# A change to a kernel

A Trainium2 kernel in raw Bass. Each change is traced through the code before it is run; then its result is given, and at the end why.

## The inputs

From the reference program:

~~~python
D_MODEL = 2048
BATCH = 1
SEQ = 256
DEPTH = 1
HEAD_DIM = 64
N_HEADS_SWA = 16
N_KV_SWA = 2
N_HEADS_FOX = 16
WINDOW = 128
BLOCK = 128
D_FF = 5632
CONV_WIDTH = 3
EPS = 1e-6
D_SWA = N_HEADS_SWA * HEAD_DIM
D_KV_SWA = N_KV_SWA * HEAD_DIM
D_FOX = N_HEADS_FOX * HEAD_DIM
D_MIX = D_SWA + D_FOX
D_IN = D_SWA + 2 * D_KV_SWA + 3 * D_FOX + N_HEADS_FOX
CTX_LEN = 256
GRID_W = 64
N_Q_HEADS = D_MODEL // (2 * HEAD_DIM)
N_KV_HEADS = N_Q_HEADS // 4
ATTN_WIDTH = N_Q_HEADS * HEAD_DIM
KV_WIDTH = N_KV_HEADS * HEAD_DIM
POOL_WINDOWS = (2, 4, 8, 16)
POOL_GROUPS = len(POOL_WINDOWS)
POOL_WIDTH = D_MODEL - ATTN_WIDTH
POOL_GROUP_DIM = POOL_WIDTH // POOL_GROUPS
MIX_WIDTH = ATTN_WIDTH + POOL_WIDTH
IN_WIDTH = ATTN_WIDTH + 2 * KV_WIDTH + POOL_WIDTH
D_FF_2 = 4 * D_MODEL
ROPE_BASE = 10000.0
N_MOD = 6
NEG_INF = -1e30
_drawn_inputs = setup_inputs
def setup_inputs(seed=0):
    out = dict(first_inputs(seed))
    for name, value in second_inputs(seed + 1).items():
        if name != "x":
            out[name + "_2"] = value
    return out
def setup_inputs(seed=0):
    import zlib
    import numpy as np
    out = dict(_drawn_inputs(seed))
    spreads = {}
    factors = {'conv_b': 3.515,
     'ctx_2': 6.005,
     'norm_attn_w_2': 8.0,
     'norm_mlp_w_2': 8.0,
     'b_ada_2': 2.928,
     'attn_sink_2': 8.0,
     'pool_scale_2': 4.858,
     'final_norm_w_2': 2.91}
    for name, (base, spread) in spreads.items():
        noise = np.random.default_rng([zlib.crc32(name.encode()), seed]).standard_normal(out[name].shape)
        drawn = base * np.exp(spread * noise) if base else spread * noise
        out[name] = __import__('jax').numpy.asarray(drawn.astype(out[name].dtype))
    for name, factor in factors.items():
        out[name] = (out[name] * factor).astype(out[name].dtype)
    return out
~~~

## The kernel

This version passes the check below. Parts that the changes do not touch are left out, as marked.

~~~python
from contextlib import ExitStack
import numpy as np
import concourse.bass as bass
from concourse import mybir
F32 = mybir.dt.float32
F32R = mybir.dt.float32r
ALU = mybir.AluOpType
ACT = mybir.ActivationFunctionType
AX_X = mybir.AxisListType.X
P = 128
TOK = 256
NB = TOK // P
D = 2048
KT = D // P
# ... lines 15 to 17 left out
N = 512
# ... lines 19 to 32 left out
FF2 = 8192
GROUPS2 = 4
WINDOWS = (2, 4, 8, 16)
# ... lines 36 to 42 stand in the diff
NEG = -1e30
C_ID, C_QS, C_TRI, C_ONE, C_ALI, C_CAU, C_MASK, C_COS, C_SIN, C_END = 0, 128, 136, 264, 392, 776, 1160, 2184, 2312, 2440
SLOPES = 2.0 ** (-8.0 * np.arange(1, HEADS + 1) / HEADS)
PV = DH + 1
BIG = 3e38
PHASES = [("in1", 9, 4), ("out1", 4, 4), ("up1a", 8, 4), ("down1a", 4, 4), ("up1b", 8, 4), ("down1b", 4, 4),
          ("up1c", 6, 4), ("down1c", 4, 3), ("in2", 5, 4), ("out2", 4, 4), ("mlp2", 32, 4)]
FIRST_LOAD, FIRST_EVAC = {}, {}
_l = _e = 0
for _name, _n, _per in PHASES:
    FIRST_LOAD[_name], FIRST_EVAC[_name] = _l, _e
# ... lines 54 to 58 left out
def constants():
# ... lines 60 to 83 left out
    for g, w in enumerate(WINDOWS):
        lo, hi = np.clip(q - w // 2, 0, TOK), np.clip(q - w // 2 + w, 0, TOK)
        pool[:, g, :] = ((s >= lo) & (s < hi)) / (hi - lo).astype(np.float32) - (s == q)
    return t, np.ascontiguousarray(pool.reshape(NB, P, len(WINDOWS) * TOK).transpose(1, 0, 2))
def build(nc, a):
    ctx = ExitStack()
# ... lines 90 to 95 left out
    KB_ = 1024
# ... lines 97 to 120 left out
    h_hi = place("h_hi", [P, KT, TOK], "h", dt=F32R)
    h_lo = place("h_lo", [P, KT, TOK], "h", 16 * KB_, F32R)
# ... lines 123 to 162 left out
    cx = p2[:, :, N:]
    final_row = place("final_row", [P, D], "ada")
    junk = place("junk", [P, N], "tmp", 8 * KB_)
    stage = place("stage", [P, 7, P], "y", 4 * KB_)
    consts = small("consts", [P, P + 8])
    ident, qscale = consts[:, 0:P], consts[:, P:P + 8]
    select = nc.alloc_sbuf_tensor_at("select", [P, HEADS], F32R, offset=small_at[0])
    small_at[0] += 64
    gains = small("gains", [P, 120])
    premix = small("premix", [P, KT])
# ... lines 173 to 175 left out
    silu = small("silu", [P, 2, KT])
    comb = small("comb", [P, KT])
    combc = small("combc", [P, KT])
# ... lines 179 to 182 left out
    dots = small("dots", [P, 2, NB, 4])
    sums = small("sums", [P, 4])
    unused = small("unused", [P, 1])
    rstd = small("rstd", [P, 4])
    rstdx = small("rstdx", [P, NB])
    rstdc = small("rstdc", [P, NB])
    sq = small("sq", [P, NB, 4])
    sqc = small("sqc", [P, NB, 4])
# ... lines 191 to 201 left out
    grow = small("grow", [16, P])
    G = ctx.enter_context(nc.psum_tensor("G", [P, 4, N], F32))
    T = ctx.enter_context(nc.psum_tensor("T", [P, 4, N], F32))
    def sem(name):
        return ctx.enter_context(nc.semaphore(name))
    x_in = [sem(f"x_in{g}") for g in range(4)]
    pre_in, pre_turned, pre_ready, pre_hi = sem("pre_in"), sem("pre_turned"), sem("pre_ready"), sem("pre_hi")
    table_in, vec_in, vec2_in, misc_in = sem("table_in"), sem("vec_in"), sem("vec2_in"), sem("misc_in")
    raw_full = [sem(f"raw_full{i}") for i in range(8)]
    hi_ready, lo_ready, step_done = sem("hi_ready"), sem("lo_ready"), sem("step_done")
    bank_evac = sem("bank_evac")
    turned, up_read = sem("turned"), sem("up_read")
    base_ready, tap1, gelu_done, conv_used, a_first, a_ready = (
        sem("base_ready"), sem("tap1"), sem("gelu_done"), sem("conv_used"), sem("a_first"), sem("a_ready"))
    vec_turned, vec2_turned, cols_ready, cols2_ready, silu_e = (
        sem("vec_turned"), sem("vec2_turned"), sem("cols_ready"), sem("cols2_ready"), sem("silu_e"))
    ada_full = [sem("ada_full0"), sem("ada_full1")]
    ada_used, ada_summed, ada_col, ada_zero = sem("ada_used"), sem("ada_summed"), sem("ada_col"), sem("ada_zero")
    squared, mean_ready, root_ready, rstd_ready = sem("squared"), sem("mean_ready"), sem("root_ready"), sem("rstd_ready")
    xn_act, xn_dve, prep_turned, tmp_act, tmp_dve, prep_hi, h_ready = (
# ... lines 222 to 229 stand in the diff
        sem("z_ready"), sem("e_ready"), sem("e1_ready"), sem("l_ready"), sem("lf_ready"), sem("c_done"), sem("c_ready"))
    qk_turned, qk_act, qk_dve = sem("qk_turned"), sem("qk_act"), sem("qk_dve")
    s_ready, es_in, masked, es_ready, p_ready, pt_turned, pt_act, pt_dve, pt_used, o_evac = (
        sem("s_ready"), sem("es_in"), sem("masked"), sem("es_ready"), sem("p_ready"), sem("pt_turned"),
        sem("pt_act"), sem("pt_dve"), sem("pt_used"), sem("o_evac"))
    dup_ready, rope_done, pooled_mm, pooled_ev = (
        sem("dup_ready"), sem("rope_done"), sem("pooled_mm"), sem("pooled_ev"))
    g_turned, g_copied, g_stored = sem("g_turned"), sem("g_copied"), sem("g_stored")
    out_ready, out_act, out_stored = sem("out_ready"), sem("out_act"), sem("out_stored")
    row_summed, row_added = sem("row_summed"), sem("row_added")
# ... lines 240 to 245 left out
    w_up2, w_down2 = tiles(a["w_mlp_up_2"][0]), tiles(a["w_mlp_down_2"][0])
    w_ada = tiles(a["w_ada_2"][0])
    def tokens(t):
# ... lines 249 to 259 stand in the diff
        return T[:, q % 4, :]
    def split_tmp(q):
        return conv[:, 2 * (q % 2):2 * (q % 2) + 2, :].rearrange("p a b -> p (a b)")
# ... lines 263 to 276 left out
    def _(sp):
# ... lines 278 to 344 left out
    def _(pool):
# ... lines 346 to 356 left out
        for k in range(3):
            pool.dma_start(stage[0:CTS, 1 + k, :], a["conv_w"][0, k].rearrange("(t p) -> t p", p=P)).then_inc(vec2_in, 16)
        pool.dma_start(stage[0:CTS, 4, :], a["conv_b"][0].rearrange("(t p) -> t p", p=P)).then_inc(vec2_in, 16)
        pool.dma_start(stage[0:96, 5, :], a["b_ada_2"][0].rearrange("(t p) -> t p", p=P)).then_inc(vec2_in, 16)
        pool.memset(ada_acc[:], 0.0).then_inc(ada_zero, 1)
        pool.wait_ge(x_in[3], 16)
        def ada(run):
            q, first, count = ADA_RUNS[run]
            part, n = ADA_ORDER[q][0], ADA_BASE[run]
            def tile(t, half, wait):
                if wait is not None:
                    pool.wait_ge(ada_used, wait)
                pool.dma_start(ada_tiles(run)[:, half, :],
                               w_ada[:, bass.ds(t + first // 2, 1), part * D + half * ADA_HALF:part * D + (half + 1) * ADA_HALF]
                               .rearrange("p a n -> p (a n)")).then_inc(ada_full[half], 16)
            if run == 0:
                tile(0, 0, None)
                tile(0, 1, None)
                with pool.Fori(1, count // 2) as t:
                    tile(t, 0, t * 2 - 1)
                    tile(t, 1, t * 2)
            else:
                with pool.Fori(0, count // 2) as t:
                    tile(t, 0, t * 2 + (n - 1))
                    tile(t, 1, t * 2 + n)
        def load_row(src):
            pool.dma_start(row[:], src.broadcast_to([P, D])).then_inc(row_full, 16)
        ada(0)
        pool.wait_ge(squared, SQUARED["in1"])
        pool.wait_ge(h_ready, PREP["in1"] + UNITS)
        pool.memset(vx1[:], 1.0).then_inc(v_ones, 1)
        pool.wait_ge(bank_evac, FIRST_EVAC["out1"])
        pool.dma_start(tab1[:], a["table"][:, C_TRI:C_MASK]).then_inc(tab1_in, 16)
# ... lines 390 to 393 left out
        ada(1)
        pool.wait_ge(o_evac, 16)
        pool.wait_ge(squared, SQUARED["out1b"])
        load_row(a["post_mix_g"])
# ... lines 398 to 417 stand in the diff
        pool.dma_start(tab2[:], a["table"][:, C_MASK:C_END]).then_inc(tab2_in, 16)
        pool.wait_ge(bank_evac, FIRST_EVAC["in2"] + 6)
        pool.memset(vx2[:], 1.0).then_inc(v_ones, 1)
        pool.wait_ge(bank_evac, FIRST_EVAC["out2"])
        pool.dma_start(pool_a[:], a["pool_table"].rearrange("p b (g t) -> p b g t", g=4)).then_inc(pool_in, 16)
        pool.dma_start(pool_w[:], a["pool_w_2"][0].rearrange("g (c p) d -> p g c d", p=P)).then_inc(pool_in, 16)
# ... lines 424 to 427 left out
        pool.dma_start(final_row[:], a["final_norm_w_2"].rearrange("(a n) -> a n", a=1).broadcast_to([P, D])).then_inc(final_in, 16)
        pool.memset(ada_acc5[:], 0.0).then_inc(y_zero, 1)
        pool.wait_ge(bank_evac, FIRST_EVAC["mlp2"])
        load_row(a["b_ada_2"][:, 5 * D:6 * D])
        pool.wait_ge(prep_turned, PREP["up2"] + UNITS)
# ... lines 433 to 435 left out
    def _(act):
        act.dma_start(consts[:], a["table"][:, C_ID:C_TRI]).then_inc(table_in, 16)
        act.dma_start(stage[0:KT, 6, :], a["pre_mix_g"][0].rearrange("(t p) -> t p", p=P)).then_inc(pre_in, 16)
        taken = [0]
        def square(src, total, out=junk):
            if taken[0]:
                act.wait_ge(squared, taken[0])
            act.activation(out[:], src, ACT.Square, accum_out=total).then_inc(squared, 1)
            taken[0] += 1
        def squares(g, src, out=junk, sums=sq):
            for b in range(NB):
                square(src(b), sums[:, b, g:g + 1], out)
        def root(name, at=0):
            act.wait_ge(mean_ready, STAT[name] + 1)
            act.activation(ssq[:, 4 + at:4 + at + NB], ssq[:, at:at + NB], ACT.Sqrt).then_inc(root_ready, 1)
        def sqrt_table():
            act.activation(unused[:], ones_col[:], ACT.Sqrt)
        def scale_rows(src, dst, r):
            def scale(q):
                cols = slice(q * UCOLS, q * UCOLS + UCOLS)
                act.activation(dst[:, 0, cols], src[:, 0, cols], ACT.Copy, scale=r(q)).then_inc(xn_act, 1)
            return scale
        def high(name, q, gain, hi, k0=0):
            act.wait_ge(prep_turned, PREP[name] + q + 1)
            if gain is None:
                ins = act.activation(pair_of(hi, q), bank(q), ACT.Copy)
            else:
                for j in range(2):
                    k = 2 * q + j
                    ins = act.activation(hi[:, k, :], bank(q)[:, TOK * j:TOK * j + TOK], ACT.Copy,
                                         scale=gain[:, k - k0:k - k0 + 1])
            ins.then_inc(prep_hi, 1)
        def high_shifted(name, q, gain, shift, hi):
# ... lines 469 to 477 left out
            act.activation(pair_of(hi, q), split_tmp(q), ACT.Copy).then_inc(prep_hi, 1)
        def hi(s, d=0):
            act.wait_ge(raw_full[s % 8], 32 * (s // 8 + 1) + d * 4)
            if s >= 4:
                act.wait_ge(step_done, s - 3 + d)
            act.activation(w_hi[:, s % 4], raw[:, s % 8],
                           ACT.Copy).then_inc(hi_ready, 1)
        def his(s, n, d=0):
            for k in range(n):
                if s + k < STEPS:
                    hi(s + k, d)
        def body(s, d=0, post=None, n=8):
            his(s + 3, 3, d)
            if post:
                post[0]()
            his(s + 6, 1, d)
            if post:
                post[1]()
            his(s + 7, n - 4, d)
        def evac(dst, parity, func=ACT.Copy, width=N, s=None, d=0, scaled=False):
            act.wait_ge(step_done, s + d)
# ... lines 499 to 534 stand in the diff
                body(s0 + 8 * c, i * 16)
                in1_evac(c, i)
        body(s0 + 64)
        evac(lambda b: p1[:, b, 8 * N:W_IN1], 0, width=W_IN1 - 8 * N, s=s0 + 72, scaled=True)
        act.wait_ge(bank_evac, FIRST_EVAC["out1"])
# ... lines 540 to 543 left out
        act.activation(lf[:], z[:], ACT.Exp, scale=-1.0).then_inc(e_ready, 1)
# ... lines 545 to 558 left out
        def exps1(j):
# ... lines 560 to 566 left out
            if j < 8:
                act.wait_ge(es_in, j + 1)
                act.activation(es[:, j % 4, :], es[:, j % 4, :], ACT.Exp).then_inc(es_ready, 1)
# ... lines 570 to 582 left out
        s0 = 2 * FIRST_LOAD["out1"]
        scale = scale_rows(o1, o1, lambda q: rstd[:, q // 4 * NB:q // 4 * NB + 1])
        root("out1a")
        act.wait_ge(rstd_ready, STAT["out1a"] + 1)
# ... lines 587 to 593 left out
        act.wait_ge(rstd_ready, STAT["out1b"] + 1)
# ... lines 595 to 614 left out
        square(G[:, 3, :], sq[:, 1, 3:4])
        root("y1")
        def new_squares(name):
            def take(g):
                act.wait_ge(x_new, X_NEW[name] + g + 1 if name != "up1" else X_NEW[name] + 2 * g + 2)
                squares(g, lambda b: x[:, b, g * N:g * N + N])
            return take
# ... lines 622 to 646 stand in the diff
            evac(lambda b: u_buf[:, b, :], c % 2, func, s=e, d=d, scaled=func == ACT.Copy)
        def post1(u, tile, du=0, dt=0):
            def taps():
                act.wait_ge(turned, u + 1 + du)
                if u >= 1:
                    act.wait_ge(conv_used, u + du)
                for j in range(CK):
                    t = (tile + j) if j < 2 else (CT1 + tile + j - 2)
                    ins = act.activation(conv[:, j, :], tt(0)[:, j, :], ACT.Identity,
                                         scale=convw[:, 2, bass.ds(t + dt, 1)], bias=convw[:, 3, bass.ds(t + dt, 1)])
                ins.then_inc(base_ready, 1)
            def gelu():
# ... lines 659 to 678 stand in the diff
            if g == "a":
                for g4 in range(4):
                    new_squares("up1")(g4)
                    if g4 < 3:
                        hi(s0 + 8 + g4)
                root("up1")
                act.wait_ge(rstd_ready, STAT["up1"] + 1)
# ... lines 686 to 688 left out
            body(s0 + 8, 0, post1(u0, tile))
            up_evac(1, s0 + 16, 0, ACT.Copy)
            with act.Fori(0, n // 2 - 1) as i:
                for c in range(2):
                    body(s0 + 16 + 8 * c, i * 16, post1(u0 + 1 + c, tile + 2 + 2 * c, i * 2, i * 4))
                    up_evac(c, s0 + 24 + 8 * c, i * 16, ACT.Copy)
            tile += 2 * n
# ... lines 696 to 702 stand in the diff
        square(u_buf[:, 0, :], dots[:, 0, 0, 3:4])
        act.wait_ge(bank_evac, FIRST_EVAC["in2"])
        square(y[:, 1, 3 * N:4 * N], sq[:, 1, 3:4])
        act.wait_ge(crossed, 5)
        square(u_buf[:, 1, :], dots[:, 0, 1, 3:4])
        root("y2")
        root("in2")
        scale = scale_rows(x, y, lambda q: rstdx[:, 0:1])
        act.wait_ge(rstd_ready, STAT["in2"] + 1)
# ... lines 712 to 715 left out
        s0 = 2 * FIRST_LOAD["in2"]
# ... lines 717 to 723 left out
        for k, col in enumerate((0, N, K2, U2, U2 + N)):
# ... lines 725 to 733 left out
            if k == 2:
                evac(lambda b: c2[:, b, :], 1, s=s0 + 8 * k + 8)
                act.wait_ge(bank_evac, FIRST_EVAC["in2"] + 8)
# ... lines 737 to 771 left out
        s0 = 2 * FIRST_LOAD["out2"]
# ... lines 773 to 790 left out
        s0, u0 = 2 * FIRST_LOAD["mlp2"], UP0["mlp2"]
# ... lines 792 to 797 left out
        def group2(s, u, d, du, begun=False, last=False):
# ... lines 799 to 808 left out
        group2(s0, u0, 0, 0, begun=True)
# ... lines 810 to 822 left out
    def _(dve):
# ... lines 824 to 828 left out
        def lo(s, d=0):
            if s >= STEPS:
                return
            dve.wait_ge(hi_ready, s + 1 + d)
            dve.tensor_tensor(w_lo[:, s % 4], raw[:, s % 8],
                              w_hi[:, s % 4].bitcast(F32), ALU.subtract).then_inc(lo_ready, 1)
        def los(s, n, d=0):
            for k in range(n):
                lo(s + k, d)
        def ada_op(run, k, d=0, dt=0):
            q, first, _ = ADA_RUNS[run]
# ... lines 840 to 859 left out
        def root(name, dst, width=D, at=0, parts=slice(0, 4), keep=None, sums=sq, meanwhile=None):
            k, cols = STAT[name], slice(at, at + NB)
            dve.wait_ge(squared, SQUARED[name])
            raw_sums = ssq[:, cols] if keep is None else keep
            link(dve.tensor_reduce(raw_sums, sums[:, :, parts], AX_X, ALU.add))
            dve.tensor_scalar(ssq[:, cols], raw_sums, 1.0 / width, EPS, ALU.mult, ALU.add).then_inc(mean_ready, 1)
            if meanwhile is not None:
                meanwhile()
            dve.wait_ge(root_ready, k + 1)
            dve.reciprocal(dst, ssq[:, 4 + at:4 + at + NB]).then_inc(rstd_ready, 1)
            dve.wait_ge(rstd_ready, k + 1)
        def scale_rows(src, dst, r, blocks=(1,)):
            def scale(q):
                cols = slice(q * UCOLS, q * UCOLS + UCOLS)
                for b in blocks:
                    ins = dve.tensor_scalar(dst[:, b, cols], src[:, b, cols], r(q, b), None, ALU.mult)
                ins.then_inc(xn_dve, 1)
            return scale
        def low(name, q, gain, hi, lo_out, k0=0):
            dve.wait_ge(prep_hi, PREP[name] + q + 1)
            if gain is None:
                ins = dve.tensor_tensor(pair_of(lo_out, q), bank(q), pair_of(hi, q).bitcast(F32), ALU.subtract)
            else:
                for j in range(2):
                    k = 2 * q + j
                    ins = dve.scalar_tensor_tensor(out=lo_out[:, k, :], in0=bank(q)[:, TOK * j:TOK * j + TOK],
                                                   scalar=gain[:, k - k0:k - k0 + 1], in1=hi[:, k, :].bitcast(F32),
                                                   op0=ALU.mult, op1=ALU.subtract)
            ins.then_inc(h_ready, 1)
        def low_shifted(name, q, hi, lo_out):
            dve.wait_ge(prep_hi, PREP[name] + q + 1)
            dve.tensor_tensor(pair_of(lo_out, q), split_tmp(q), pair_of(hi, q).bitcast(F32), ALU.subtract).then_inc(h_ready, 1)
        dve.memset(ones_col[:], 1.0)
# ... lines 893 to 912 stand in the diff
            link(dve.tensor_scalar(flat, flat, 1.0, None, ALU.add))
            link(dve.reciprocal(flat, flat))
            link(dve.tensor_tensor(flat, flat, gains[:, 0:32], ALU.mult))
        def in1_tile(k, i=0):
            half = k % 2
            dve.wait_ge(ada_full[half], 16 + i * 32 + 16 * (k // 2))
            for c in range(2):
                ins = dve.scalar_tensor_tensor(out=ada_acc[:, c, half, :], in0=ada_w[:, half, :],
                                               scalar=silu[:, c, bass.ds(i * 2 + k // 2, 1)],
# ... lines 922 to 933 stand in the diff
                if k % 2 == 1:
                    in1_tile(2 + k // 2, i)
        los(s0 + 67, 4)
        in1_tile(30)
        los(s0 + 71, 4)
        dve.wait_ge(vec2_turned, 1)
        dve.tensor_copy(convw[:].rearrange("p a b -> p (a b)"), T[:, 1, 0:4 * CTS])
        dve.tensor_copy(bada[:], T[:, 2, 0:96]).then_inc(cols2_ready, 1)
        dve.wait_ge(cols2_ready, 1)
        dve.memset(lf48[:], 0.0)
        dve.wait_ge(bank_evac, FIRST_EVAC["out1"])
# ... lines 945 to 1019 left out
        for j in range(HEADS):
# ... lines 1021 to 1023 left out
            dve.tensor_copy(pt1[:, (2 * j + 1) % 4, :], T[:, 1, 0:3 * P]).then_inc(pt_dve, 1)
# ... lines 1025 to 1033 left out
        scale = scale_rows(o1, o1, lambda q, b: rstd[:, q // 4 * NB + b:q // 4 * NB + b + 1])
# ... lines 1035 to 1039 left out
        s0 = 2 * FIRST_LOAD["out1"]
# ... lines 1041 to 1049 left out
        low("out1", 6, gains[:, GRP:], h_hi, h_lo)
        low("out1", 7, gains[:, GRP:], h_hi, h_lo)
        lo(s0 + 5)
        def weighed(c, b):
            dve.tensor_tensor(y[:, b, c * N:c * N + N], G[:, 2 * (c % 2) + b, :], row[:, c * N:c * N + N],
                              ALU.mult).then_inc(bank_evac, 1)
        tile = 0
# ... lines 1057 to 1063 stand in the diff
                dve.wait_ge(row_full, 16)
            if c < 3:
                dve.wait_ge(squared, SQUARED["out1b"] + 2 * c + 2)
                for b in range(NB):
                    weighed(c, b)
        dve.wait_ge(squared, SQUARED["y1"] - 1)
        weighed(3, 0)
        dve.wait_ge(x_again, 16)
        root("y1", rstd[:, 0:NB], meanwhile=lambda: weighed(3, 1))
        dve.wait_ge(bank_evac, FIRST_EVAC["up1a"])
        def residual(q, z=None):
            cols = slice(q * UCOLS, q * UCOLS + UCOLS)
            for b in range(NB):
                src = y[:, b, cols] if z is None else z(b)
                ins = dve.scalar_tensor_tensor(out=x[:, b, cols], in0=src, scalar=rstd[:, b:b + 1], in1=x[:, b, cols],
                                               op0=ALU.mult, op1=ALU.add)
            ins.then_inc(x_new, 1)
        def begin(s, rows, low):
            rows(0)
            rows(1)
            rows(2)
            low(0)
# ... lines 1086 to 1105 stand in the diff
            adas = list(adas)
            for k in range(k0, n):
                lo(s + 3 + k, d)
                if post and k == 2:
                    post[0]()
                elif post and k == 3:
                    post[1]()
                elif not post or k >= 4:
                    left = n - k if not post else n - max(k, 4)
                    for _ in range(-(-len(adas) // left)):
                        ada_op(*adas.pop(0))
        def post1(u, tile, a_tile, du=0, dt=0):
            def taps():
                dve.wait_ge(base_ready, u + 1 + du)
                for tap in (1, 0):
                    k = 2 - tap
                    for j in range(CK):
                        t = (tile + j) if j < 2 else (CT1 + tile + j - 2)
                        ins = dve.scalar_tensor_tensor(out=conv[:, j, k:TOK], in0=tt(0)[:, j, 0:TOK - k],
                                                       scalar=convw[:, tap, bass.ds(t + dt, 1)], in1=conv[:, j, k:TOK],
                                                       op0=ALU.mult, op1=ALU.add)
                    if tap:
                        ins.then_inc(tap1, 1)
                        dve.wait_ge(tap1, u + 1 + du)
                ins.then_inc(up_read, 1)
            def product():
                hi, lo_ = (t[:, bass.ds(a_tile + dt, 2), :] for t in (a_hi, a_lo))
                dve.wait_ge(gelu_done, u + 1 + du)
                dve.tensor_tensor(prod[:], conv[:, 0:2, :], conv[:, 2:4, :], ALU.mult).then_inc(conv_used, 1)
                dve.wait_ge(conv_used, u + 1 + du)
                dve.tensor_copy(hi, prod[:]).then_inc(a_first, 1)
                dve.wait_ge(a_first, u + 1 + du)
                dve.tensor_tensor(lo_, prod[:], hi.bitcast(F32), ALU.subtract).then_inc(a_ready, 1)
            return taps, product
        def down_evac(c, e, d=0):
            dve.wait_ge(step_done, e + d)
            for b in range(NB):
                dve.tensor_tensor(y[:, b, c * N:c * N + N], y[:, b, c * N:c * N + N], G[:, 2 * (c % 2) + b, :],
                                  ALU.add).then_inc(bank_evac, 1)
# ... lines 1145 to 1151 stand in the diff
            dve.wait_ge(crossed, c + 1)
            for b in range(NB):
                cross(c, b, y[:, b, cols])
        def cross(c, b, z):
# ... lines 1156 to 1178 stand in the diff
                root("up1", rstdx[:], keep=xx[:])
                link(dve.tensor_scalar(xx[:], xx[:], D * EPS, None, ALU.add))
                dve.wait_ge(y_zero, 1)
            if n == 8:
                with dve.Fori(0, n - 1) as i:
                    body(s0 + 8, i * 8, post1(u0, tile, 0, i, i * 2),
                         adas=[(run_up, first + k, i * each, i * (each // 2)) for k in range(each)])
            else:
                for c in range(1, n):
                    body(s0 + 8 * c, 0, post1(u0 + c - 1, tile + 2 * c - 2, 2 * c - 2),
                         adas=[(run_up, first + each * (c - 1) + k) for k in range(each)])
# ... lines 1190 to 1204 stand in the diff
            else:
                dve.wait_ge(step_done, 2 * FIRST_LOAD["in2"])
            dve.tensor_tensor(y[:, b, 3 * N:4 * N], y[:, b, 3 * N:4 * N], G[:, 2 + b, :], ALU.add).then_inc(bank_evac, 1)
            dve.wait_ge(bank_evac, FIRST_EVAC["in2"] - NB + b + 1)
            dve.tensor_tensor(u_buf[:, b, :], y[:, b, 3 * N:4 * N], row[:, 3 * N:4 * N], ALU.mult).then_inc(crossed, 1)
            dve.wait_ge(crossed, 3 + b + 1)
            cross(3, b, u_buf[:, b, :])
        root("y2", rstd[:, 0:NB])
        dve.wait_ge(squared, SQUARED["in2"])
# ... lines 1214 to 1220 left out
        dve.tensor_scalar(ssq[:, 0:NB], sums[:, 0:NB], D * EPS, 1.0 / D, ALU.max, ALU.mult).then_inc(mean_ready, 1)
        dve.wait_ge(root_ready, STAT["in2"] + 1)
        dve.reciprocal(rstdx[:], ssq[:, 4:4 + NB]).then_inc(rstd_ready, 1)
        dve.wait_ge(rstd_ready, STAT["in2"] + 1)
# ... lines 1225 to 1248 left out
        s0 = 2 * FIRST_LOAD["in2"]
# ... lines 1250 to 1292 left out
        s0 = 2 * FIRST_LOAD["out2"]
# ... lines 1294 to 1332 left out
        def group2(s, u, d, du, first=0, dk=0, dt=0, begun=False, last=False):
            for c in range(4):
                body(s + 8 * c, d, post2(u + c - 1, c - 1, du) if c else None,
                     adas=[(ADA_LAST, first + 2 * c + k, dk, dt) for k in range(2)], k0=5 if begun and c == 0 else 0)
# ... lines 1337 to 1384 left out
        s0, u0 = 2 * FIRST_LOAD["mlp2"], UP0["mlp2"]
        dve.wait_ge(y_zero, 2)
        group2(s0, u0, 0, 0, begun=True)
# ... lines 1388 to 1391 left out
        for b in range(NB):
            for c in (0, 2):
                dve.tensor_scalar(y[:, b, c * N:c * N + N], y[:, b, c * N:c * N + N], rstdx[:, b:b + 1], None,
                                  ALU.mult).then_inc(out_ready, 1)
    @block.tensor
    def _(pe):
        def step(s, parity, acts, kt, first, last, ready=None, d=0, width=N):
# ... lines 1399 to 1413 left out
        def steps(s, k0, k1, parity, acts, ready, e=None, d=0, de=0, per=8, width=N):
            if k0 == 0 and e is not None and not (isinstance(e, int) and e <= 0):
                pe.wait_ge(bank_evac, e + de)
            for k in range(k0, k1):
                step(s + k, parity, acts, STEPK * k, k == 0, k == per - 1, ready(k), d, width)
        def prepped(name):
            return lambda k: (h_ready, PREP[name] + k + 1)
# ... lines 1421 to 1431 stand in the diff
                pe.wait_ge(x_in[q // 2], 16)
            if q >= 4:
                pe.wait_ge(h_ready, PREP[name] + q - 3)
            for j in range(2):
                for b in range(NB):
                    mm = pe.transpose(bank(q)[:, TOK * j + b * P:TOK * j + b * P + P],
                                      src[:, b, (2 * q + j) * P:(2 * q + j + 1) * P], ident)
            mm.then_inc(prep_turned, 1)
        def turns(name, src, first=0, last=UNITS):
            for q in range(first, last):
                turn(name, src, q)
# ... lines 1443 to 1450 left out
        def last_steps(s, acts, kt, ready):
# ... lines 1452 to 1455 left out
            for b in range(NB):
                for k in range(2):
                    for j in range(STEPK):
                        wh, wl = w_hi[:, (s + k) % 4, j, :], w_lo[:, (s + k) % 4, j, :]
                        hi, lo = acts
# ... lines 1461 to 1478 left out
                pe.wait_ge(ada_col, q)
            for c in range(len(accs(q))):
                ada_part(q, c)
# ... lines 1482 to 1500 stand in the diff
            for c in range(2):
                steps(s0 + 16 + 8 * c, 0, 8, c, H, r, 2 * (c + 1), i * 16, i * 4)
        steps(s0 + 64, 0, 8, 0, H, r, 14, width=W_IN1 - 8 * N)
        pe.wait_ge(vec2_in, 16 * 5)
        for k in range(4):
            pe.transpose(T[:, 1, k * CTS:(k + 1) * CTS], stage[0:CTS, 1 + k, :], ident[0:CTS, 0:CTS])
        pe.transpose(T[:, 2, 0:96], stage[0:96, 5, :], ident[0:96, 0:96]).then_inc(vec2_turned, 1)
# ... lines 1508 to 1510 left out
        for g in range(7):
            if g == 2:
                pe.wait_ge(tab1_in, 16)
                pe.wait_ge(lf_ready, 1)
                pe.matmul(G[0:48, 1, 0:TOK], lf48[:, 0, :], tab1[:, TRI:TRI + TOK], start=True, stop=False)
                pe.matmul(G[0:48, 1, P:TOK], lf48[:, 1, :], tab1[:, TRI:TRI + P], start=False, stop=True).then_inc(c_done, 1)
# ... lines 1517 to 1591 left out
        s0, e0, r = 2 * FIRST_LOAD["out1"], FIRST_EVAC["out1"], prepped("out1")
# ... lines 1593 to 1609 left out
        for g, n, fin_up, fin_down in (("a", 8, None, 1), ("b", 8, 2, 3), ("c", 6, None, 4)):
            s0, e0, u0, r = 2 * FIRST_LOAD["up1" + g], FIRST_EVAC["up1" + g], UP0["up1" + g], prepped("up1")
            sd, ed = 2 * FIRST_LOAD["down1" + g], FIRST_EVAC["down1" + g]
            per = 8 if n == 8 else 6
# ... lines 1614 to 1644 left out
        s0, e0, r = 2 * FIRST_LOAD["in2"], FIRST_EVAC["in2"], prepped("in2")
# ... lines 1646 to 1728 left out
        s0, e0, r = 2 * FIRST_LOAD["out2"], FIRST_EVAC["out2"], prepped("out2")
# ... lines 1730 to 1746 left out
        s0, e0, u0, r = 2 * FIRST_LOAD["mlp2"], FIRST_EVAC["mlp2"], UP0["mlp2"], prepped("up2")
# ... lines 1748 to 1766 left out
        group2(s0, e0, u0, begun=3)
# ... lines 1768 to 1789 left out
~~~

## The check

Each version is built for the chip and then run in the instruction-level simulator with its race detector on. The run must end, and the outputs must be finite and agree with the reference within bounds. A version can fail by a data race, a semaphore race, a deadlock, NaN or inf, wrong values, a read of memory that it has not written, or a refusal by the build. The simulator fills memory that was never written with NaN and refuses most reads of bytes that still belong to an earlier tile.

## Change 1, to the kernel above

~~~diff
--- before.py
+++ after.py
@@ -36,7 +36,7 @@
 PG = 256
 ADA_HALF = 1024
 ADA_ORDER = ((0, (0, 1)), (3, (2,)), (1, (0, 1)), (4, (2,)), (2, (0,)), (5, (0,)))
-ADA_RUNS = ((0, 0, 32), (2, 0, 2), (2, 2, 14), (1, 0, 32), (2, 16, 16), (3, 0, 32), (4, 0, 16), (4, 16, 16), (5, 0, 32))
+ADA_RUNS = ((0, 0, 32), (2, 0, 2), (2, 2, 14), (1, 0, 2), (1, 2, 30), (2, 16, 16), (3, 0, 32), (4, 0, 16), (4, 16, 16), (5, 0, 32))
 ADA_LAST = len(ADA_RUNS) - 1
 ADA_BASE = [sum(r[2] for r in ADA_RUNS[:n]) for n in range(len(ADA_RUNS))]
 ADA_END = [max(b + r[2] for b, r in zip(ADA_BASE, ADA_RUNS) if r[0] == q) for q in range(len(ADA_ORDER))]
@@ -222,8 +222,8 @@
         sem("xn_act"), sem("xn_dve"), sem("prep_turned"), sem("tmp_act"), sem("tmp_dve"), sem("prep_hi"), sem("h_ready"))
     x_new, crossed, block_done = sem("x_new"), sem("crossed"), sem("block_done")
     vchain = sem("vchain")
-    row_full, x_again, ctx_in, ctx_scaled, tab1_in, tab2_in, pool_in, final_in = (
-        sem("row_full"), sem("x_again"), sem("ctx_in"), sem("ctx_scaled"), sem("tab1_in"), sem("tab2_in"), sem("pool_in"), sem("final_in"))
+    row_full, x_again, ctx_in, tab1_in, tab2_in, pool_in, final_in = (
+        sem("row_full"), sem("x_again"), sem("ctx_in"), sem("tab1_in"), sem("tab2_in"), sem("pool_in"), sem("final_in"))
     y_zero, v_ones, va_ready, vb_ready, v2_ready = (
         sem("y_zero"), sem("v_ones"), sem("va_ready"), sem("vb_ready"), sem("v2_ready"))
     z_ready, e_ready, e1_ready, l_ready, lf_ready, c_done, c_ready = (
@@ -249,11 +249,11 @@
         return t[0].rearrange("(b p) n -> p b n", p=P)
     C_C, C_CTX, PRE_MIX, GRP, PRE_FFN, NORM_A, NORM_M, POOL_S = [16 * i for i in range(8)]
     PREP = {"in1": 0, "out1": 8, "up1": 16, "in2": 24, "ctx": 32, "out2": 40, "up2": 48}
-    NORMED = {"out1": 0, "in2": 8, "up2": 16}
+    NORMED = {"out1": 0, "ctx": 8, "in2": 16, "up2": 24}
     SHIFTED = {"in2": 0, "ctx": 8, "up2": 16}
     X_NEW = {"up1": 0, "in2": 8, "out2": 16, "final": 21}
     STAT = {"in1": 0, "out1a": 1, "out1b": 2, "y1": 3, "up1": 4, "ctx": 5, "y2": 6, "in2": 7, "up2": 8, "final": 9}
-    SQUARED = {"in1": 8, "out1a": 12, "out1b": 16, "y1": 24, "up1": 32, "ctx": 52, "y2": 55, "in2": 56, "up2": 64, "final": 72}
+    SQUARED = {"in1": 8, "out1a": 12, "out1b": 16, "y1": 24, "up1": 32, "ctx": 48, "y2": 55, "in2": 56, "up2": 64, "final": 72}
     UNITS = 8
     UCOLS = 2 * P
     def bank(q):
@@ -398,20 +398,16 @@
         pool.wait_ge(prep_turned, PREP["out1"] + UNITS)
         pool.dma_start(x[:], tokens(a["x"])).then_inc(x_again, 16)
         ada(2)
+        ada(3)
         pool.wait_ge(x_new, X_NEW["up1"] + UNITS)
         pool.memset(y[:], 0.0).then_inc(y_zero, 1)
-        for run in range(3, 7):
+        for run in range(4, 8):
             ada(run)
         pool.wait_ge(ada_col, 4)
         load_row(a["post_ffn_g"])
-        ada(7)
+        ada(8)
         pool.wait_ge(ada_col, 5)
         pool.dma_start(cx, tokens(a["ctx_2"])).then_inc(ctx_in, 16)
-        pool.wait_ge(ctx_in, 16)
-        pool.wait_ge(squared, SQUARED["ctx"])
-        pool.wait_ge(rstd_ready, STAT["ctx"] + 1)
-        for b in range(NB):
-            pool.tensor_scalar(cx[:, b, :], cx[:, b, :], rstdc[:, b:b + 1], None, ALU.mult).then_inc(ctx_scaled, 1)
         pool.wait_ge(g_copied, 1)
         pool.dma_start(ada_rows.rearrange("r (t p) -> t (r p)", p=P), grow[:]).then_inc(g_stored, 16)
         pool.wait_ge(h_ready, PREP["ctx"] + UNITS)
@@ -499,36 +495,44 @@
             for b in range(NB):
                 scale = rstdx[:, b:b + 1] if scaled else 1.0
                 act.activation(dst(b), G[:, 2 * parity + b, 0:width], func, scale=scale).then_inc(bank_evac, 1)
+        act.wait_ge(table_in, 16)
+        act.activation(unused[:], ident[:, 0:1], ACT.Exp)
         act.wait_ge(pre_ready, 1)
-        for q in range(4):
+        s0 = 2 * FIRST_LOAD["in1"]
+        def first_high(q):
             high("in1", q, premix, h_hi)
-        his(0, 4)
-        high("in1", 4, premix, h_hi)
-        high("in1", 5, premix, h_hi)
-        his(4, 1)
-        high("in1", 6, premix, h_hi)
-        high("in1", 7, premix, h_hi)
-        his(5, 2)
-        def first_squares(g0):
-            def take():
-                if g0 == 0:
-                    act.wait_ge(cols_ready, 1)
-                    act.activation(silu[:].rearrange("p a b -> p (a b)"), gains[:, 0:32], ACT.Exp,
-                                   scale=-1.0).then_inc(silu_e, 1)
-                for g in range(g0, g0 + 2):
-                    squares(g, lambda b: x[:, b, g * N:g * N + N])
-            return take
+        def x_squares(g):
+            squares(g, lambda b: x[:, b, g * N:g * N + N])
+        first_high(0)
+        hi(s0)
+        first_high(1)
+        hi(s0 + 1)
+        first_high(2)
+        first_high(3)
+        act.wait_ge(cols_ready, 1)
+        act.activation(silu[:].rearrange("p a b -> p (a b)"), gains[:, 0:32], ACT.Exp, scale=-1.0).then_inc(silu_e, 1)
+        his(s0 + 2, 3)
+        first_high(4)
+        first_high(5)
+        hi(s0 + 5)
+        first_high(6)
+        first_high(7)
+        his(s0 + 6, 2)
+        x_squares(0)
+        hi(s0 + 8)
+        x_squares(1)
+        hi(s0 + 9)
+        x_squares(2)
+        hi(s0 + 10)
+        x_squares(3)
+        root("in1")
+        his(s0 + 11, 3)
         s0 = 2 * FIRST_LOAD["in1"]
         def in1_evac(c, i=0):
             evac(lambda b: p1[:, b, bass.ds(i * (2 * N) + c * N, N)], c, s=s0 + 8 * c + 8, d=i * 16, scaled=True)
-        first_squares(0)()
-        his(s0 + 7, 1)
-        first_squares(2)()
-        his(s0 + 8, 3)
-        root("in1")
         act.wait_ge(rstd_ready, STAT["in1"] + 1)
         in1_evac(0)
-        body(s0 + 8)
+        his(s0 + 14, 5)
         in1_evac(1)
         with act.Fori(1, 4) as i:
             for c in range(2):
@@ -622,25 +626,25 @@
         def begin(s, high, scale=lambda q: None):
             scale(0)
             scale(1)
+            high(0)
             scale(2)
-            high(0)
+            high(1)
             scale(3)
-            high(1)
+            high(2)
+            scale(4)
             hi(s + 2)
-            scale(4)
-            high(2)
             scale(5)
+            high(3)
+            high(4)
+            scale(6)
+            scale(7)
             hi(s + 3)
-            scale(6)
-            high(3)
-            scale(7)
-            high(4)
+            high(5)
             hi(s + 4)
-            high(5)
+            high(6)
             hi(s + 5)
-            high(6)
+            high(7)
             hi(s + 6)
-            high(7)
             hi(s + 7)
         begin(2 * FIRST_LOAD["up1a"], lambda q: high("up1", q, gains[:, PRE_FFN:], h_hi))
         def up_evac(c, e, d, func):
@@ -659,20 +663,45 @@
                 act.wait_ge(up_read, u + 1 + du)
                 act.activation(conv[:, 0:2, :], conv[:, 0:2, :], ACT.Gelu_apprx_tanh).then_inc(gelu_done, 1)
             return taps, gelu
-        def norms(c):
-            def both():
-                act.wait_ge(bank_evac, FIRST_EVAC["down1c"] + 2 * c + 2)
-                squares(c, lambda b: y[:, b, c * N:c * N + N])
-                act.wait_ge(crossed, c + 1)
-                squares(c, lambda b: y[:, b, c * N:c * N + N], sums=dots[:, 0])
-            def context():
-                if c >= 1:
-                    act.wait_ge(ctx_in, 16)
-                    for g in (2 * c - 2, 2 * c - 1):
-                        squares(g, lambda b: cx[:, b, g * N:g * N + N], sums=sqc)
-                if c == 2:
-                    root("ctx")
-            return both, context
+        def y_squares(c):
+            act.wait_ge(bank_evac, FIRST_EVAC["down1c"] + 2 * c + 2)
+            squares(c, lambda b: y[:, b, c * N:c * N + N])
+            act.wait_ge(crossed, c + 1)
+            squares(c, lambda b: y[:, b, c * N:c * N + N], sums=dots[:, 0])
+        def ctx_squares(g):
+            squares(g, lambda b: cx[:, b, g * N:g * N + N], sums=sqc)
+        ctx_scale = scale_rows(cx, cx, lambda q: rstdc[:, 0:1])
+        def down_body(s, c):
+            if c == 1:
+                his(s + 3, 3)
+                y_squares(0)
+                his(s + 6, 3)
+            elif c == 2:
+                act.wait_ge(ctx_in, 16)
+                hi(s + 3)
+                ctx_squares(0)
+                hi(s + 4)
+                ctx_squares(1)
+                hi(s + 5)
+                y_squares(1)
+                hi(s + 6)
+                ctx_squares(2)
+                hi(s + 7)
+                ctx_squares(3)
+                hi(s + 8)
+            else:
+                hi(s + 3)
+                root("ctx")
+                hi(s + 4)
+                act.wait_ge(rstd_ready, STAT["ctx"] + 1)
+                for q in range(4):
+                    ctx_scale(q)
+                hi(s + 5)
+                y_squares(2)
+                hi(s + 6)
+                for q in range(4, UNITS):
+                    ctx_scale(q)
+                hi(s + 7)
         tile = 0
         for g, n in zip("abc", UPS1):
             s0, u0 = 2 * FIRST_LOAD["up1" + g], UP0["up1" + g]
@@ -696,7 +725,10 @@
             s0, per = 2 * FIRST_LOAD["down1" + g], 8 if n == 8 else 6
             body(s0, 0, post1(u0 + n - 1, tile - 2), per)
             for c in range(1, 4):
-                body(s0 + per * c, post=norms(c - 1) if n == 6 else None, n=5 if n == 6 and c == 3 else per)
+                if n == 6:
+                    down_body(s0 + per * c, c)
+                else:
+                    body(s0 + per * c, n=per)
         act.wait_ge(bank_evac, FIRST_EVAC["in2"] - 1)
         square(y[:, 0, 3 * N:4 * N], sq[:, 0, 3:4])
         act.wait_ge(crossed, 4)
@@ -893,20 +925,10 @@
         dve.wait_ge(pre_turned, 1)
         dve.tensor_copy(premix[:], G[:, 3, 0:KT]).then_inc(pre_ready, 1)
         dve.wait_ge(pre_ready, 1)
-        for q in range(4):
+        s0 = 2 * FIRST_LOAD["in1"]
+        def first_low(q):
             low("in1", q, premix, h_hi, h_lo)
-        los(0, 4)
-        low("in1", 4, premix, h_hi, h_lo)
-        low("in1", 5, premix, h_hi, h_lo)
-        lo(4)
-        low("in1", 6, premix, h_hi, h_lo)
-        low("in1", 7, premix, h_hi, h_lo)
-        los(5, 2)
-        s0 = 2 * FIRST_LOAD["in1"]
         def silu_columns():
-            dve.wait_ge(vec_turned, 1)
-            dve.tensor_copy(gains[:], G[:, 3, P:P + 120]).then_inc(cols_ready, 1)
-            dve.wait_ge(cols_ready, 1)
             dve.wait_ge(silu_e, 1)
             dve.wait_ge(ada_zero, 1)
             flat = silu[:].rearrange("p a b -> p (a b)")
@@ -922,12 +944,27 @@
                                                in1=ada_acc[:, c, half, :], op0=ALU.mult, op1=ALU.add)
             ins.then_inc(ada_used, 1)
             dve.wait_ge(ada_used, i * 4 + k + 1)
+        first_low(0)
+        lo(s0)
+        first_low(1)
+        lo(s0 + 1)
+        dve.wait_ge(vec_turned, 1)
+        dve.tensor_copy(gains[:], G[:, 3, P:P + 120]).then_inc(cols_ready, 1)
+        dve.wait_ge(cols_ready, 1)
+        first_low(2)
+        first_low(3)
+        los(s0 + 2, 3)
+        first_low(4)
+        first_low(5)
         silu_columns()
-        los(s0 + 7, 2)
+        lo(s0 + 5)
+        first_low(6)
+        first_low(7)
+        los(s0 + 6, 3)
         in1_tile(0)
         los(s0 + 9, 2)
+        root("in1", rstdx[:])
         in1_tile(1)
-        root("in1", rstdx[:])
         with dve.Fori(0, 7) as i:
             for k in range(8):
                 lo(s0 + 11 + k, i * 8)
@@ -1057,7 +1094,7 @@
         for c in range(4):
             for k in range(3 if c == 0 else 0, 7 if c == 3 else 8):
                 lo(s0 + 8 * c + 3 + k)
-                if (k in (5, 7) if c == 0 else k in (0, 1, 2, 3) if c == 3 else k % 2):
+                if (k in (3, 5, 7) if c == 0 else k in (1, 3, 5) if c == 3 else k % 2):
                     ada_op(2, tile)
                     tile += 1
             if c == 0:
@@ -1086,20 +1123,20 @@
             rows(3)
             low(1)
             rows(4)
-            lo(s + 2)
             low(2)
             rows(5)
-            lo(s + 3)
+            lo(s + 2)
             rows(6)
             low(3)
             rows(7)
             low(4)
+            lo(s + 3)
+            low(5)
             lo(s + 4)
-            low(5)
+            low(6)
             lo(s + 5)
-            low(6)
+            low(7)
             lo(s + 6)
-            low(7)
             lo(s + 7)
         begin(2 * FIRST_LOAD["up1a"], residual, lambda q: low("up1", q, gains[:, PRE_FFN:], h_hi, h_lo))
         def body(s, d=0, post=None, n=8, adas=(), k0=0):
@@ -1145,7 +1182,7 @@
         def times_row(c):
             if c == 0:
                 dve.wait_ge(row_full, 32)
-            dve.wait_ge(squared, SQUARED["up1"] + (2, 6, 14)[c])
+            dve.wait_ge(squared, SQUARED["up1"] + (2, 10, 18)[c])
             cols = slice(c * N, c * N + N)
             dve.tensor_tensor(y[:, :, cols], y[:, :, cols], row[:, cols].unsqueeze(1).broadcast_to([P, NB, N]),
                               ALU.mult).then_inc(crossed, 1)
@@ -1156,23 +1193,40 @@
             link(dve.tensor_tensor_reduce(out=conv[:, 0:2, :].rearrange("p a b -> p (a b)"), in0=z, in1=x[:, b, c * N:c * N + N],
                                           scale=2.0, scalar=0.0, op0=ALU.mult, op1=ALU.add,
                                           accum_out=dots[:, 1, b, c:c + 1]))
-        def rowed(c):
-            def turned_row():
-                if c == 1:
-                    dve.wait_ge(g_turned, 1)
-                    dve.tensor_copy(grow[:], T[0:16, 3, 0:P]).then_inc(g_copied, 1)
-                if c == 2:
-                    root("ctx", rstdc[:], sums=sqc)
-            return lambda: times_row(c), turned_row
+        def down_body(s, c):
+            if c == 1:
+                los(s + 3, 3)
+                times_row(0)
+                lo(s + 6)
+                combine(comb, NORM_A, 1)
+                combine(combc, NORM_A, 7)
+                los(s + 7, 2)
+            elif c == 2:
+                los(s + 3, 3)
+                times_row(1)
+                dve.wait_ge(g_turned, 1)
+                dve.tensor_copy(grow[:], T[0:16, 3, 0:P]).then_inc(g_copied, 1)
+                los(s + 6, 3)
+            else:
+                lo(s + 3)
+                root("ctx", rstdc[:], sums=sqc)
+                los(s + 4, 2)
+                times_row(2)
+                lo(s + 6)
+                for q in range(UNITS):
+                    ctx_scale(q)
+                lo(s + 7)
+        ctx_scale = scale_rows(cx, cx, lambda q, b: rstdc[:, b:b + 1])
         def combine(dst, norm, part):
             link(dve.tensor_scalar(dst[:], adac[:, part, :], 1.0, None, ALU.add))
             link(dve.tensor_tensor(dst[:], dst[:], gains[:, norm:norm + KT], ALU.mult))
         tile = 0
-        for g, n, run_up, run_down, fin_up, fin_down in (("a", 8, 3, 4, None, 1), ("b", 8, 5, 6, 2, 3),
-                                                         ("c", 6, 7, None, None, 4)):
+        for g, n, run_up, run_down, fin_up, fin_down in (("a", 8, 4, 5, None, 1), ("b", 8, 6, 7, 2, 3),
+                                                         ("c", 6, 8, None, None, 4)):
             s0, u0 = 2 * FIRST_LOAD["up1" + g], UP0["up1" + g]
-            first, each = (4, 4) if n == 8 else (1, 3)
-            body(s0, adas=[(run_up, k) for k in range(first)], k0=5 if g == "a" else 0)
+            first, each = {"a": (2, 4), "b": (4, 4), "c": (1, 3)}[g]
+            begun = [(3, 0), (3, 1)] if g == "a" else []
+            body(s0, adas=begun + [(run_up, k) for k in range(first)], k0=5 if g == "a" else 0)
             if fin_up is not None:
                 ada_finish(fin_up)
             if g == "a":
@@ -1190,15 +1244,15 @@
             tile += 2 * n
             s0, per = 2 * FIRST_LOAD["down1" + g], 8 if n == 8 else 6
             for c in range(4):
-                post = post1(u0 + n - 1, tile - 2, 2 * n - 2) if c == 0 else rowed(c - 1) if n == 6 else None
-                body(s0 + per * c, 0, post, 5 if n == 6 and c == 3 else per,
-                     adas=[(run_down, 4 * c + k) for k in range(4)] if run_down is not None else ())
+                if n == 6 and c:
+                    down_body(s0 + per * c, c)
+                else:
+                    body(s0 + per * c, 0, post1(u0 + n - 1, tile - 2, 2 * n - 2) if c == 0 else None, per,
+                         adas=[(run_down, 4 * c + k) for k in range(4)] if run_down is not None else ())
                 if n == 8 or c < 3:
                     down_evac(c, s0 + per * c + per)
                 if c == 0 and fin_down is not None:
                     ada_finish(fin_down)
-        combine(comb, NORM_A, 1)
-        combine(combc, NORM_A, 7)
         for b in range(NB):
             if b == 0:
                 dve.wait_ge(block_done, 2)
@@ -1421,11 +1475,9 @@
         H, A = [(h_hi, h_lo)], [(a_hi, a_lo)]
         def turn(name, src, q):
             if name in NORMED:
-                if name in ("out1", "in2"):
+                if name != "up2":
                     pe.wait_ge(xn_act, NORMED[name] + q + 1)
                 pe.wait_ge(xn_dve, NORMED[name] + q + 1)
-            if name == "ctx" and q == 0:
-                pe.wait_ge(ctx_scaled, NB)
             if name == "up1":
                 pe.wait_ge(x_new, X_NEW[name] + q + 1)
             if name == "in1" and q % 2 == 0:
@@ -1482,19 +1534,25 @@
         def first_sum(c):
             pe.wait_ge(ada_used, ADA_END[0])
             ada_part(0, c)
+        def keep_busy(n):
+            for _ in range(n):
+                pe.transpose(G[:, 2, 0:P], ident, ident)
         pe.wait_ge(table_in, 16)
+        keep_busy(2)
+        turns("in1", x, 0, 1)
         pe.wait_ge(pre_in, 16)
         pe.transpose(G[:, 3, 0:KT], stage[0:KT, 6, :], ident[0:KT, 0:KT]).then_inc(pre_turned, 1)
-        turns("in1", x, 0, 4)
+        turns("in1", x, 1, 4)
+        pe.wait_ge(pre_ready, 1)
+        pe.wait_ge(vec_in, 16 * 9)
+        pe.transpose(G[:, 3, P:P + 120], stage[0:120, 0, :], ident[0:120, 0:120]).then_inc(vec_turned, 1)
+        keep_busy(6)
         s0, r = 2 * FIRST_LOAD["in1"], prepped("in1")
         steps(s0, 0, 2, 0, H, r)
         turns("in1", x, 4, 6)
         steps(s0, 2, 3, 0, H, r)
         turns("in1", x, 6, 8)
-        steps(s0, 3, 4, 0, H, r)
-        pe.wait_ge(vec_in, 16 * 9)
-        pe.transpose(G[:, 3, P:P + 120], stage[0:120, 0, :], ident[0:120, 0:120]).then_inc(vec_turned, 1)
-        steps(s0, 4, 8, 0, H, r)
+        steps(s0, 3, 8, 0, H, r)
         pe.wait_ge(cols_ready, 1)
         steps(s0 + 8, 0, 8, 1, H, r)
         with pe.Fori(0, 3) as i:
~~~

### Trace

1. Hunks in order.
 - `ADA_RUNS`: (1,0,32) becomes (1,0,2) and (1,2,30); run numbers from 3 shift.
 - Semaphore `ctx_scaled` goes; `NORMED` gains "ctx"; `SQUARED["ctx"]` 52→48.
 - Pool: `ada(3)` moves ahead of the `y` memset; the scaling of `cx` goes.
 - ACT start: an Exp into `unused`, and a new order of highs, `hi`, silu and squares.
 - ACT and DVE `begin` are reordered.
 - ACT and DVE get `down_body` in down1c, with `ctx_scale`; `times_row` thresholds change; `combine` moves earlier.
 - DVE: in1 start order, the ada slots in out1, the run table.
 - PE: waits in `turn`, `keep_busy` into G bank 2, and the `vec` transpose moves earlier.

2. Run sizes. Bases are now 0, 32, 34, 48, 50, 80, 96, 128, 144, 160. The sum is still 192, and `ADA_END` per q is unchanged.
 - Out1 ops for run 2: 3+4+4+3 = 14, equal to its count.
 - Group a: `begun` gives two ops of run 3, then run 4 has 2 + 7·4 = 30.
 - Down a: run 5, 16. Group b: run 6, 4+28 = 32; run 7, 16. Group c: run 8, 1+15 = 16.
 - In group a's first body, k0=5 with four ops: ceilings 2, 1, 1 empty the list.
 - Every count agrees.

3. Can Pool and DVE block each other around the split? `ada(3)` has one trip: half 0 waits `ada_used` 47, half 1 waits 48. DVE reaches 48 in out1 without needing `x_new`. Pool then waits `x_new` 8, which `begin` produces before any ada op. Pool zeroes `y` and loads run 4; t=0 waits 49 and 50, t=7 waits 63 and 64, t=14 waits 77 and 78. DVE has (3,0) and (3,1) ahead of (4,0), so 49 and 50 arrive. The loader's row tile is `t + first // 2` = t+1, right for first=2. The body of `ada_tiles` and of `ada_op` is left out, so the place of run 3's tiles cannot be confirmed; no printed line contradicts it.

4. In1 start, the cyclic risk.
 - PE: turn 0, pre transpose, turns 1–3, `pre_ready`, `vec_in`, vec transpose, steps 0–1, turns 4–5, step 2, turns 6–7, steps 3–7.
 - DVE: low 0, lo 0, low 1, lo 1, then `vec_turned`. Turns below 4 need no low, so PE reaches the vec transpose.
 - ACT waits `cols_ready` after high 3, and DVE gives it before low 2. `hi(4)` waits `step_done` 1; step 0 needs only high, low, hi and lo 0.
 - High 4 needs turn 4, after step 1. Low 2–3, lo 2–4, low 4–5 let step 2 run; turn 7 needs `h_ready` 4, already given.
 - `hi(7)` waits 4 steps; step 3 has lo 3. `hi(8)` waits 5, `hi(10)` waits 7; step 6 needs low 6 and lo 6, both given.
 - DVE takes lo 9–10 and then `root`, which waits `squared` 8; ACT has eight squares before its own `root`. No cycle.
 - ACT continues 11–13, then 14–18; the loop resumes at 19. `hi(18)` waits `step_done` 15, and DVE's loop has been producing lo 11 onward.
 - The issuer of `vec_in` is left out.

5. Does `keep_busy` touch a bank in use? It writes G bank 2, while DVE reads bank 3 (`premix`, then `gains`). The rewrite of bank 3 follows `pe.wait_ge(pre_ready, 1)`. Parity 1 takes banks 2 and 3 only after `cols_ready`. The operand `ident` follows `table_in`. The Trainium skill's PSUM page makes a bank shared by two engines the hazard; here no second engine touches bank 2. PE writes land in issue order, and nothing reads the scratch result.

6. ACT's early Exp reads `ident[:, 0:1]` after `table_in` 16, so it reads loaded bytes. The silu Exp reads `gains` after `cols_ready`; `silu_columns` waits `silu_e`. `x_squares` follows high 7, hence turn 7 and `x_in[3]`.

7. Square counts in down1c, starting at 32: y0 four →36; ctx 0 and 1 →40; y1 →44; ctx 2 and 3 →48; y2 →52; then 53 to 56. `SQUARED["ctx"]` = 48 fits. `times_row` waits 34, 42 and 50, each exactly two squares into its y group, before the in-place multiply by `row`. `y2` = 55 and `in2` = 56 still hold.

8. Step coverage, per 6: ACT c=1 3+3, c=2 six, c=3 five; DVE 3+1+2, 3+3, 1+2+1+1. No step is dropped or doubled.

9. Waits in down1c.
 - c=1: both reach s+5, then y0 and `times_row(0)` meet.
 - c=2: ACT waits `ctx_in` before hi(s+3). Pool's DMA needs `ada_col` 5, given by `ada_finish(4)` at the end of c=0; DVE is past it before c=1, so nothing there needs ACT's later steps. y1 waits four evacuations, made at the end of c=1.
 - `g_turned` is now waited on before lo(s+6) instead of after. A PE transpose between chunks is harmless, since steps through s+5 have their lows; its actual line is left out.
 - c=3: DVE lo(s+3) and then mean; ACT `root("ctx")` precedes hi(s+4); `rstd_ready` 6 comes back. `times_row(2)` follows lo(s+5), whose hi precedes `y_squares(2)`.

10. Who orders the accesses to `cx`? ACT waits `ctx_in`; its scaling of block 0 waits `rstd_ready` 6, which depends on all 48 squares. DVE scales block 1 after the same `root`. PE's `turn` for "ctx" waits on both `xn_act` and `xn_dve`, from 8. In2 follows at 16, and up2, DVE only, at 24. So every unit's wait names its own increment. Pool's lost waits covered only the removed scaling; its later tab2 load still waits `h_ready` for all ctx units.

11. `combine` at c=1 reads `adac` parts 1 and 7, both from q=2, finished in up1b. `comb` is first read in in2, later. The closures are defined before their calls.

12. `begin`: hi(s+2) and hi(s+3) wait only on the previous phase. High 4 precedes hi(s+3), high 5 precedes hi(s+4). Turn 5 needs low 1, turn 7 needs low 3 and rows 7, all reachable. This would block only if PE placed step 3 ahead of turn 4 or step 4 ahead of turn 5; those PE lines are left out, while in1's printed order has no such placement.

13. Weighing: no fault is found in the printed lines. The remaining danger is a hang from hidden PE order (`begin`, `g_turned`), or the place of run 3's tiles. The riskiest new access is the two-engine in-place scaling of `cx`, closed by `pe.wait_ge(xn_act, NORMED[name] + q + 1)` with its `xn_dve` partner and by `rstd_ready`. The forecast is a pass.

Verdict before the run: it passes the check (chance of passing: 82 in 100).

### Result

The version passed the check. It also gave the right result on a Trainium2 chip.

## Why change 1 passed

A near version failed with a data race:

~~~text
PsumBankConflict: PSUM bank conflict (core 0): PE WRITE(G) and the earlier DVE READ(G) both use PSUM bank 3, partitions 0-31, and nothing orders them: the earlier instruction is DVE instruction #2 and engine PE is only synchronized with DVE instructions through #0.
Prior Instruction I-5830 : DVE TensorCopy wait:S[pre_turned]>=1 out=[dt.float32@premix_97_set:[[16, 128], [1, 16]]] in=[dt.float32@G_set+1536:[[2048, 128], [1, 16]]]  update:S[pre_ready]++1
[cut]
~~~

From that version to this one:

~~~diff
--- before.py
+++ after.py
@@ -1204,9 +1204,8 @@
             elif c == 2:
                 los(s + 3, 3)
+                times_row(1)
                 dve.wait_ge(g_turned, 1)
                 dve.tensor_copy(grow[:], T[0:16, 3, 0:P]).then_inc(g_copied, 1)
-                lo(s + 6)
-                times_row(1)
-                los(s + 7, 2)
+                los(s + 6, 3)
             else:
                 lo(s + 3)
@@ -1545,4 +1544,5 @@
         pe.transpose(G[:, 3, 0:KT], stage[0:KT, 6, :], ident[0:KT, 0:KT]).then_inc(pre_turned, 1)
         turns("in1", x, 1, 4)
+        pe.wait_ge(pre_ready, 1)
         pe.wait_ge(vec_in, 16 * 9)
         pe.transpose(G[:, 3, P:P + 120], stage[0:120, 0, :], ident[0:120, 0:120]).then_inc(vec_turned, 1)
~~~

The place most easily broken is G bank 3 at the start of in1. PE turns the pre-mix gain into `G[:, 3, 0:KT]`, and DVE reads it with `dve.tensor_copy(premix[:], G[:, 3, 0:KT]).then_inc(pre_ready, 1)`. PE then writes `G[:, 3, P:P + 120]`. Before the change that second write followed turns 4 to 7, which wait on `h_ready`. `h_ready` comes from `low`, and DVE runs `low` after `pre_ready`. The change puts the write right after turns 1 to 3, which carry no such wait, so `pe.wait_ge(pre_ready, 1)` must order it.

The near version lacks that line. Its message names DVE TensorCopy I-5830, reading `G_set+1536` into premix, and a PE write to bank 3. The PE instruction is cut from the message; it is likely the `stage[0:120, 0, :]` transpose. The columns are disjoint, but the message counts the bank, and the PSUM page states the same rule: two engines in one bank and quadrant must be ordered, whatever the address. `vec_in` comes from DMAs and says nothing of DVE's read.

`keep_busy` writes bank 2, which no other engine uses at that time. The near version also places `times_row(1)` differently; the message does not concern it.

The trace in hindsight. The forecast was right. Step 5 decided it: it closed bank 3 with `pe.wait_ge(pre_ready, 1)`, the line the near version lacks, though step 13 ranked the scaling of `cx` as riskier. Step 12 is false at "This would block only if PE placed step 3 ahead of turn 4 or step 4 ahead of turn 5". ACT also runs `high(6)` before `hi(s + 5)` and `high(7)` before `hi(s + 6)`, so step 5 ahead of turn 6, or step 6 ahead of turn 7, would block too. The recounts of runs, squares and steps hold. Steps 3, 4, 9 and 12 left hidden points open (the place of run 3's tiles, the issuer of `vec_in`, the `g_turned` transpose, PE's order). The pass shows that none of them fails the check.

To carry over. When a PE write is moved earlier into a PSUM bank and quadrant that another engine reads, look for the wait that the old position gave indirectly, and require one that covers that read, for example on its own semaphore or, as `h_ready` did before the change, on a later compute increment of the reading engine, even where the columns are disjoint.
